# A change to a kernel

A Trainium2 kernel in Tile. Each change is traced through the code before it is run; then its result is given, and at the end why.

## The inputs

From the reference program:

~~~python
D_MODEL = 2048
BATCH = 1
SEQ = 256
DEPTH = 1
CHUNK = 64
Q_BLOCK = 128
D_CONV = D_MODEL // 2
D_ATTN = D_MODEL - D_CONV
N_HEADS = 8
HEAD_DIM = D_ATTN // N_HEADS // 2
V_DIM = 2 * HEAD_DIM
CONV_WIDTH = 31
N_GROUPS = 4
EXPERTS_PER_GROUP = 8
N_EXPERTS = N_GROUPS * EXPERTS_PER_GROUP
TOP_K = 2
D_EXPERT = 512
D_Q = N_HEADS * 2 * HEAD_DIM
D_V = N_HEADS * V_DIM
D_IN = 2 * D_CONV + 2 * D_Q + D_V
EPS = 1e-6
kernel_name = "hymba_conformer_diffattn_hiermoe_block"
_drawn_inputs = setup_inputs
def setup_inputs(seed: int = 0) -> dict:
    key = jax.random.key(seed)
    ks = jax.random.split(key, 24)
    nrm = lambda k, shape, s: jax.random.normal(k, shape, jnp.float32) * s
    L = DEPTH
    return {
        "x": nrm(ks[0], (BATCH, SEQ, D_MODEL), 1.0),
        "norm1_g": 1.0 + nrm(ks[1], (L, D_MODEL), 0.02),
        "w_in": nrm(ks[2], (L, D_MODEL, D_IN), D_MODEL ** -0.5),
        "conv_dw_kernel": nrm(ks[3], (L, CONV_WIDTH, D_CONV), CONV_WIDTH ** -0.5),
        "conv_dw_bias": nrm(ks[4], (L, D_CONV), 0.02),
        "conv_ln_g": 1.0 + nrm(ks[5], (L, D_CONV), 0.02),
        "conv_ln_b": nrm(ks[6], (L, D_CONV), 0.02),
        "q_norm_g": 1.0 + nrm(ks[7], (L, 2, HEAD_DIM), 0.02),
        "k_norm_g": 1.0 + nrm(ks[8], (L, 2, HEAD_DIM), 0.02),
        "lambda_q1": nrm(ks[9], (L, HEAD_DIM), 0.1),
        "lambda_k1": nrm(ks[10], (L, HEAD_DIM), 0.1),
        "lambda_q2": nrm(ks[11], (L, HEAD_DIM), 0.1),
        "lambda_k2": nrm(ks[12], (L, HEAD_DIM), 0.1),
        "subln_g": 1.0 + nrm(ks[13], (L, V_DIM), 0.02),
        "w_out": nrm(ks[14], (L, D_CONV + D_V, D_MODEL), (D_CONV + D_V) ** -0.5),
        "norm2_g": 1.0 + nrm(ks[15], (L, D_MODEL), 0.02),
        "w_group": nrm(ks[16], (L, D_MODEL, N_GROUPS), D_MODEL ** -0.5),
        "b_group": nrm(ks[17], (L, N_GROUPS), 0.01),
        "w_router": nrm(ks[18], (L, N_GROUPS, D_MODEL, EXPERTS_PER_GROUP), D_MODEL ** -0.5),
        "b_router": nrm(ks[19], (L, N_GROUPS, EXPERTS_PER_GROUP), 0.01),
        "w_gate": nrm(ks[20], (L, N_EXPERTS, D_MODEL, D_EXPERT), D_MODEL ** -0.5),
        "w_up": nrm(ks[21], (L, N_EXPERTS, D_MODEL, D_EXPERT), D_MODEL ** -0.5),
        "w_down": nrm(ks[22], (L, N_EXPERTS, D_EXPERT, D_MODEL), D_EXPERT ** -0.5),
    }
def setup_inputs(seed=0):
    import zlib
    import numpy as np
    out = dict(_drawn_inputs(seed))
    spreads = {}
    factors = {'conv_ln_g': 7.878,
     'lambda_q1': 2.862,
     'lambda_k1': 4.396,
     'b_group': 26.112,
     'b_router': 15.378,
     'conv_ln_b': 6.842,
     'q_norm_g': 5.19,
     'k_norm_g': 4.46,
     'lambda_k2': 3.823,
     'subln_g': 7.346,
     'norm2_g': 3.041}
    for name, (base, spread) in spreads.items():
        noise = np.random.default_rng([zlib.crc32(name.encode()), seed]).standard_normal(out[name].shape)
        drawn = base * np.exp(spread * noise) if base else spread * noise
        out[name] = __import__('jax').numpy.asarray(drawn.astype(out[name].dtype))
    for name, factor in factors.items():
        out[name] = (out[name] * factor).astype(out[name].dtype)
    return out
~~~

## The kernel

This version passes the check below. Parts that the changes do not touch are left out, as marked.

~~~python
import math
from contextlib import ExitStack
import concourse.bass as bass
import concourse.tile as tile
from concourse import mybir
from concourse.bass import ds
from concourse._compat import with_exitstack
F32 = mybir.dt.float32
F32R = mybir.dt.float32r
BF = mybir.dt.bfloat16
I32 = mybir.dt.int32
U32 = mybir.dt.uint32
AF = mybir.ActivationFunctionType
ALU = mybir.AluOpType
AX = mybir.AxisListType
EPS = 1e-6
S, D = 256, 2048
NT = 2
# ... lines 19 to 25 stand in the diff
D_IN = 5120
C = 64
# ... lines 28 to 40 stand in the diff
OFF, _o = {}, 0
for _n, _w in _COLS:
    OFF[_n] = (_o, _o + _w)
# ... lines 44 to 46 left out
def block_kernel(ctx, tc, x, xT, par, w_in, w_out, w_gu, w_dn, out):
    nc = tc.nc
    cst = ctx.enter_context(tc.tile_pool(name="cst", bufs=1))
    wp = ctx.enter_context(tc.tile_pool(name="wp", bufs=1))
    def unit(i, shape, dt=F32):
        return wp.tile(shape, dt, name=f"u{i}")
# ... lines 53 to 60 left out
    def P(n):
        a, b = OFF[n]
        return pr[:, a:b]
    XT, XH, XL, RING, CY, OT, QZ = (0, 1), (2, 3), (4, 5), (6, 7, 0, 1), (8, 9), (10, 11), (12, 13)
    HB, CACC, KT, VT, SP, ACC = 14, 15, 16, 17, (18, 19, None), OT
# ... lines 66 to 71 left out
    win = [unit(IN_UNITS[i], [128, 2048]) for i in range(4)]
    for q in range(4):
        nc.sync.dma_start(xT_s[q // 2][:, 4 * (q % 2):4 * (q % 2) + 4], xTv[:, 4 * q:4 * q + 4])
        for p in range(2):
# ... lines 76 to 82 stand in the diff
                   allow_small_or_imprecise_dtypes=True)
    ident = cst.tile([128, 128], F32, name="ident")
    nc.vector.tensor_scalar(ident, jp, 0.0, None, op0=ALU.is_equal)
    before = cst.tile([128, 128], BF, name="before")
    nc.vector.tensor_scalar(before, jp, 0.0, None, op0=ALU.is_gt)
    ones_b = cst.tile([128, 128], BF, name="ones_b")
    nc.vector.memset(ones_b, 1.0)
    mean_w = cst.tile([128, 128], F32, name="mean_w")
    nc.vector.memset(mean_w, 1.0 / DC)
    slots = cst.tile([128, C], F32, name="slots")
    nc.gpsimd.iota(slots, pattern=[[1, C]], base=1, channel_multiplier=0,
                   allow_small_or_imprecise_dtypes=True)
    back = cst.tile([128, NT, EPG], F32, name="back")
    nc.gpsimd.iota(back, pattern=[[0, NT], [1, EPG]], base=-EPG, channel_multiplier=0,
# ... lines 97 to 108 stand in the diff
        return i, pbank.tile([128, 512], F32, name=f"b{i}")
    def tmp(shape=(128, 512)):
        i = free_tmps.pop(0)
# ... lines 112 to 120 stand in the diff
        nc.scalar.activation(h, ssq, AF.Sqrt, bias=eps_c, scale=1.0 / n)
        nc.vector.reciprocal(y, h)
        newton(y, v, h, nc.vector)
        return y
    def rstd_bits(ssq, n, y, name, eng):
        shape = [128, ssq.shape[1]]
        v, h = sm.tile(shape, F32, name=name + "v"), sm.tile(shape, F32, name=name + "h")
        i = sm.tile(shape, I32, name=name + "i")
        eng.tensor_scalar(v, ssq, 1.0 / n, EPS, op0=ALU.mult, op1=ALU.add)
        nc.vector.tensor_scalar(i, v.bitcast(I32), 1, None, op0=ALU.logical_shift_right)
        nc.vector.tensor_scalar(y.bitcast(I32), i, -1.0, float(0x5F3759DF), op0=ALU.mult, op1=ALU.add)
        for _ in range(3):
# ... lines 133 to 183 stand in the diff
        while not done():
            vector_phase(IDLE, IDLE)
            tensor_phase(0)
            now += 1
            k += 1
            assert k < 1000, [(u["p"], u["n"]) for u in units]
    xh = [unit(i, [128, 8, S], F32R) for i in XH]
    xl = [unit(i, [128, 8, S], F32R) for i in XL]
    def split_x(kb):
        g, i, k = pr[:, kb:kb + 1], kb // 8, kb % 8
        nc.scalar.activation(xh[i][:, k], xT_s[i][:, k], AF.Copy, scale=g)
        nc.vector.scalar_tensor_tensor(xl[i][:, k], xT_s[i][:, k], g, xh[i][:, k].bitcast(F32),
                                       op0=ALU.mult, op1=ALU.subtract)
    rstd1 = cst.tile([128, NT], F32, name="rstd1")
# ... lines 198 to 218 stand in the diff
        for k in range(2):
            nc.vector.scalar_tensor_tensor(ljunk, lam[:, 2 * k], 1.0, lam[:, 2 * k + 1],
                                           op0=ALU.mult, op1=ALU.mult, accum_out=ldot[:, k:k + 1])
        free_tmps.append(i)
# ... lines 223 to 227 left out
        nc.vector.tensor_scalar(qg[:, 1:2], P("sg"), 1.0 - LAM_INIT, None, op0=ALU.mult)
        wrv = P("wr").rearrange("p (k c) -> p k c", k=KB)
        nc.gpsimd.tensor_tensor(wrv, wrv, P("g2")[:, :, None].to_broadcast([128, KB, 36]), op=ALU.mult)
    hb, cacc = unit(HB, [128, 8, S]), unit(CACC, [128, 8, S])
    qz = [unit(i, [128, NH, S]) for i in QZ]
    kT, vt = unit(KT, [128, NH, S]), unit(VT, [128, NT, 1024])
# ... lines 234 to 236 left out
    conv_left = [8 * TAPS]
    def conv_tap(b, j):
        conv_left[0] -= 1
        d = TAPS - 1 - j
        if d == 0:
            nc.vector.tensor_scalar(cacc[:, b], hb[:, b], ck[:, b, j:j + 1], P("cb")[:, b:b + 1],
                                    op0=ALU.mult, op1=ALU.add)
        else:
            nc.vector.scalar_tensor_tensor(cacc[:, b, d:], hb[:, b, :S - d], ck[:, b, j:j + 1],
                                           cacc[:, b, d:], op0=ALU.mult, op1=ALU.add)
# ... lines 247 to 308 stand in the diff
        b0, tp = bank()
        for b in range(4):
# ... lines 311 to 365 stand in the diff
    def attend(t, g, s, st):
        nk = t + 1
# ... lines 368 to 374 stand in the diff
            v = ps.rearrange("p (h k) -> p h k", k=K)
            for j in range(nh):
# ... lines 377 to 402 stand in the diff
        for j in range(nh):
# ... lines 404 to 422 stand in the diff
            h = h0 + j
            o = st["po"][1][:, (s * nh + j) * 128:(s * nh + j + 1) * 128]
            for kt in range(nk):
                nc.tensor.matmul(o, av[:, j, kt], vt[:, kt, h * VD:(h + 1) * VD],
# ... lines 427 to 458 stand in the diff
    ssq2 = cst.tile([128, NT, 4], F32, name="ssq2")
    wr0 = OFF["wr"][0]
# ... lines 461 to 487 stand in the diff
                             start=kb == 0, stop=kb == KB - 1)
        free_tmps.append(i)
    steps = []
# ... lines 491 to 495 left out
    at = 0
# ... lines 497 to 510 left out
    def split(j):
        key, lhs, _, k, _, _, _ = steps[j]
# ... lines 513 to 526 left out
        if k == 1 and streams:
            name, u, src = streams.pop(0)
            wts[name] = stream(u, src)
# ... lines 530 to 542 stand in the diff
                    rl = [bank()[1] for _ in range(NT)]
                lhs = (cy["h"], cy["l"]) if lhs == "c" else (ot["h"], ot["l"])
            if j == 0:
# ... lines 546 to 561 left out
            for k2 in range(2):
                for t in range(NT):
                    ts = slice(t * 128, (t + 1) * 128)
# ... lines 565 to 573 left out
            if pk[0] == "in":
                kind, half = ORDER[pk[1]]
                gen = {"c": gated, "q": queries, "k": keys, "v": values}[kind](half, ps[pk])
                acts[kind, half] = start(gen, 1, lambda: "n1" in acts and acts["n1"]["end"] and acts["sc"]["end"])
                if kind == "v":
                    g = half
                    for t in range(NT):
                        st = {}
                        subs = [start(attend(t, g, s, st), 2 + g, lambda g=g: all(
# ... lines 583 to 596 stand in the diff
        return v.to_broadcast([128, NT, n])
    sst = cst.tile([128, NT], F32, name="sst")
    nc.vector.tensor_reduce(sst, ssq2, axis=AX.X, op=ALU.add)
    rstd2 = rstd_act(sst, D, [cst.tile([128, NT], F32, name="r2" + x) for x in "vyh"])
# ... lines 601 to 606 left out
    nc.vector.tensor_reduce(gm, gl, axis=AX.X, op=ALU.max)
    nc.vector.tensor_tensor(geq, gl, bc(gm, NG), op=ALU.is_equal)
    nc.vector.tensor_tensor(geq, geq, back[:, :, :NG], op=ALU.mult)
    nc.vector.tensor_reduce(gf, geq, axis=AX.X, op=ALU.min)
# ... lines 611 to 624 left out
    A = small(NE, "A", BF)
    nc.vector.tensor_tensor(A.rearrange("p t (g e) -> p t g e", g=NG), goh4,
                            a8[:, :, None, :].to_broadcast([128, NT, NG, EPG]), op=ALU.mult)
    cnt = bank()[1]
    nc.tensor.matmul(cnt[:, 0:NE], before, A[:, 0], start=True, stop=True)
    nc.tensor.matmul(cnt[:, NE:2 * NE], ones_b, A[:, 0], start=True, stop=False)
# ... lines 631 to 636 stand in the diff
    W = small(NE, "W")
    cmaxi = cst.tile([128, 1], I32, name="cmaxi")
    def combine_weights():
        cmax = cst.tile([128, 1], F32, name="cmax")
        nc.vector.tensor_reduce(cmax, cnt[:, 2 * NE:3 * NE], axis=AX.X, op=ALU.max)
        nc.vector.tensor_copy(cmaxi, cmax)
        gd, ge, gs, gw = small(NG, "gd"), small(NG, "ge"), small(1, "gs"), small(1, "gw")
        nc.vector.tensor_tensor(gd, gl, bc(gm, NG), op=ALU.subtract)
        nc.scalar.activation(ge, gd, AF.Exp)
        nc.vector.tensor_reduce(gs, ge, axis=AX.X, op=ALU.add)
        nc.vector.reciprocal(gw, gs)
        dm, ex, e1, r1, w1, w2 = (small(1, "dm"), small(1, "ex"), small(1, "e1"), small(1, "r1"),
                                  small(1, "w1"), small(1, "w2"))
        nc.vector.tensor_tensor(dm, top[:, :, 1:2], top[:, :, 0:1], op=ALU.subtract)
        nc.scalar.activation(ex, dm, AF.Exp)
        nc.vector.tensor_scalar(e1, ex, 1.0, None, op0=ALU.add)
        nc.vector.reciprocal(r1, e1)
        nc.vector.tensor_tensor(w1, r1, gw, op=ALU.mult)
        nc.vector.tensor_tensor(w2, w1, ex, op=ALU.mult)
        c8, d8 = small(EPG, "c8"), small(EPG, "d8")
        nc.vector.tensor_tensor(c8, oh1, bc(w1, EPG), op=ALU.mult)
        nc.vector.tensor_tensor(d8, oh2, bc(w2, EPG), op=ALU.mult)
        nc.vector.tensor_tensor(c8, c8, d8, op=ALU.add)
# ... lines 660 to 672 stand in the diff
    def dispatch_g(cols):
        dg = ek.tile([128, NT, 2, C], F32, name="dg", bufs=1)
        for t in range(NT):
# ... lines 676 to 678 left out
        return dg
    def dispatch_s(cols):
        dw = ek.tile([128, NT, 2, C], F32, name="dw", bufs=1)
        for t in range(NT):
# ... lines 683 to 703 stand in the diff
                for g in range(2):
                    nc.tensor.matmul(gu[64 * g:64 * g + 64], tT[:, kb, i * C:(i + 1) * C], w[:, k2, g],
                                     start=kb == 0, stop=kb == KB - 1, skip_group_check=True)
        hid = ek.tile([128, DE], F32, name="hid", bufs=2)
        nc.scalar.activation(hid[64:128], gu[0:64], AF.Silu)
        nc.vector.tensor_tensor(hid[0:64], hid[64:128], gu[64:128], op=ALU.mult)
        return hid
    def flip_hidden(hid):
        tp = tp_ps()
        tv = tp[:, :256].rearrange("p (f c) -> p f c", f=4)
# ... lines 714 to 725 left out
    def down(hTs, w):
        ps = mm_ps()
# ... lines 728 to 742 left out
    NP = NE // 2
    E_RING = [2, 3, 4, 5, 12, 13, 16, 17, 14, 15, 8, 9] + LATE
    chunks = {}
# ... lines 746 to 751 left out
        chunks[e, c] = stream(i, w_gu[e, c] if c < 8 else w_dn[e, c - 8])
# ... lines 753 to 767 left out
    dg = dispatch_g(cols(0))
    tT = ek.tile([128, KB, 2 * C], F32, name="tT")
    for p in range(NP):
        first, last = p == 0, p == NP - 1
        hids = []
# ... lines 773 to 788 stand in the diff
        pend = None
        for n in range(5):
            if n < 4:
# ... lines 792 to 798 stand in the diff
                    ns = slice((n - 1) * 512, n * 512)
                    for t in range(NT):
                        nc.sync.dma_start(ov[t][:, ns], acc[t][:, ns])
# ... lines 802 to 804 left out
    with tc.If(n_max > C):
        pe_ = cst.tile([128, 2, NT], F32, name="pe_")
        we_ = cst.tile([128, NT], F32, name="we_")
        with tc.For_i(0, NE, 1) as e:
            nc.vector.tensor_copy(we_, W[:, :, ds(e, 1)].rearrange("p t o -> p (t o)"))
            for i in range(2):
                nc.vector.tensor_scalar(pe_[:, i], pos[:, :, ds(e, 1)].rearrange("p t o -> p (t o)"),
                                        float((i + 1) * C), None, op0=ALU.subtract)
            with tc.For_i(0, (S - C + 2 * C - 1) // (2 * C), 1) as s:
                oc = [((lambda t, i=i: pe_[:, i, t:t + 1]), (lambda t: we_[:, t:t + 1])) for i in range(2)]
# ... lines 815 to 821 stand in the diff
                hTs = [flip_hidden(gate_up(tT, i, ch[:8])) for i in range(2)]
                for n in range(4):
                    scatter(down(hTs, [ch[8 + n]] * 2), dwT, acc, n)
                nc.vector.tensor_scalar(pe_, pe_, 2.0 * C, None, op0=ALU.subtract)
# ... lines 826 to 837 left out
        return np.repeat(v, 128, axis=0)
# ... lines 839 to 853 left out
    first = {"q": 8, "k": 12, "v": 16}
# ... lines 855 to 867 left out
def kernel(**inputs):
# ... lines 869 to 872 left out
    for name, a in zip(_INS, layout(**inputs)):
        arrays[f"in_{name}_dram"] = a
        args.append(nc.dram_tensor(f"in_{name}_dram", a.shape, mybir.dt.from_np(a.dtype),
                                   kind="ExternalInput").ap())
    args.append(nc.dram_tensor("out_0_dram", (S, D), F32, kind="ExternalOutput").ap())
# ... lines 878 to 881 left out
~~~

## The check

Each version is built for the chip and then run in the instruction-level simulator with its race detector on. The run must end, and the outputs must be finite and agree with the reference within bounds. A version can fail by a data race, a semaphore race, a deadlock, NaN or inf, wrong values, a read of memory that it has not written, or a refusal by the build. The simulator fills memory that was never written with NaN and refuses most reads of bytes that still belong to an earlier tile. Tile gives a tile its slot at its first write; tiles of one tag take their slots in the order in which the code first writes them, while other ready work may be reordered; a deadlock over slots is found when the kernel is built. The race detector takes semaphore waits and drains, with what follows from them, as order. Queue order serves between TensorE's matmuls and transposes, except in the row-tile case below; on another engine it does not order a compute instruction's write after an earlier compute instruction's read, whatever the distance. It also counts as data races, when nothing orders them, two engines on one PSUM bank and 32-partition quadrant, reads included; two matmuls from different row tiles of one tiling mode into one bank and quadrant; and two Pool instructions in which different Q7 cores both read or both write the same 16 partitions, the cores being counted from each operand's start partition. A wait on an engine's compute instruction covers its earlier compute instructions. Most reads of SBUF or PSUM bytes last written under another tensor's name are refused, padding included.

## Change 1, to the kernel above

~~~diff
--- before.py
+++ after.py
@@ -19,7 +19,7 @@
 KB = D // 128
 DC = 1024
 TAPS = 31
-ORDER = [("c", 0), ("c", 1), ("c", 2), ("q", 0), ("k", 0), ("v", 0), ("q", 1), ("k", 1), ("v", 1), ("c", 3)]
+ORDER = [('c', 0), ('c', 1), ('c', 2), ('k', 0), ('k', 1), ('q', 0), ('c', 3), ('v', 0), ('q', 1), ('v', 1)]
 NH, HD, VD = 8, 64, 128
 NE, NG, EPG = 32, 4, 8
 DE = 512
@@ -28,13 +28,13 @@
 LAM_INIT = 0.8 - 0.6 * math.exp(-0.3 * 0)
 NEG = -1.0e30
 OUT_RING = 2
-PACE_A, PACE_V = 1.6, 1.5
+PACE_A, PACE_V = 1.3, 1.25
 PARTS = (0, 1, "c")
-LAG_P, LAG_V = 1, 1
 TAP = 0.38
-IDLE = 1.5
+IDLE = 2.5
 SC_AT = 4
-SAVE, NTMP, NORM1_AT = 0.0, 6, 8
+WARM, WARM2 = 12, 3
+SAVE, NTMP, NORM1_AT = 0.0, 6, 5
 MANUAL = {mybir.EngineType.PE, mybir.EngineType.Activation, mybir.EngineType.DVE, mybir.EngineType.Pool}
 _COLS = [("g1", 16), ("g2", 16), ("lam", 4 * HD), ("qg", 1), ("kg", 1), ("sg", 1), ("rb", 36), ("cb", 8),
          ("lng", 8), ("lnb", 8), ("wr", KB * 36), ("ck", 8 * TAPS)]
@@ -76,7 +76,8 @@
             cs = slice(p * 1024, (p + 1) * 1024)
             nc.sync.dma_start(win[q][:, cs], w_in[q][:, cs])
     xs = cst.tile([128, NT, D], F32, name="xs")
-    nc.sync.dma_start(xs, x.rearrange("(t p) d -> p t d", p=128))
+    for t in range(NT):
+        nc.sync.dma_start(xs[:, t], x[t * 128:(t + 1) * 128])
     win += [stream(IN_UNITS[i], w_in[i]) for i in (4, 5)]
     jp = cst.tile([128, 128], F32, name="jp")
     nc.gpsimd.iota(jp, pattern=[[1, 128]], base=0, channel_multiplier=-1,
@@ -97,12 +98,13 @@
                    allow_small_or_imprecise_dtypes=True)
     place = cst.tile([128, NT, EPG], U32, name="place")
     nc.gpsimd.iota(place, pattern=[[0, NT], [1, EPG]], base=0, channel_multiplier=0)
+    dummy = cst.tile([128, 1], F32, name="dummy")
     eps_c = cst.tile([128, 1], F32, name="eps_c")
     nc.vector.memset(eps_c, EPS)
     front = ExitStack()
     wk = front.enter_context(tc.tile_pool(name="wk", bufs=2))
     sm = front.enter_context(tc.tile_pool(name="sm", bufs=2))
-    pbank = front.enter_context(tc.tile_pool(name="pbank", bufs=1, space=bass.MemoryType.PSUM))
+    pbank = ctx.enter_context(tc.tile_pool(name="pbank", bufs=1, space=bass.MemoryType.PSUM))
     free_banks, free_tmps = list(range(8)), list(range(NTMP))
     def bank():
         i = free_banks.pop(0)
@@ -112,9 +114,13 @@
         return i, wk.tile(list(shape), F32, name=f"t{i}", bufs=1)
     def newton(y, v, h, eng):
         eng.tensor_tensor(h, y, y, op=ALU.mult)
-        eng.tensor_tensor(h, h, v, op=ALU.mult)
-        eng.tensor_scalar(h, h, -0.5, 1.5, op0=ALU.mult, op1=ALU.add)
-        eng.tensor_tensor(y, h, y, op=ALU.mult)
+        if eng is nc.gpsimd:
+            eng.tensor_tensor(h, h, v, op=ALU.mult)
+            eng.tensor_scalar(h, h, -0.5, 1.5, op0=ALU.mult, op1=ALU.add)
+            eng.tensor_tensor(y, h, y, op=ALU.mult)
+        else:
+            eng.scalar_tensor_tensor(h, h, -0.5, v, op0=ALU.mult, op1=ALU.mult)
+            eng.scalar_tensor_tensor(y, h, 1.5, y, op0=ALU.add, op1=ALU.mult)
     def rstd_act(ssq, n, tiles):
         v, y, h = tiles
         nc.vector.tensor_scalar(v, ssq, 1.0 / n, EPS, op0=ALU.mult, op1=ALU.add)
@@ -133,51 +139,56 @@
             newton(y, v, h, eng)
         return y
     units, taps = [], []
-    room = [0.0, 0.0]
+    room = {"A": 0.0, "D": 0.0, "P": 0.0}
     now = 0
-    def start(gen, prio, ready=None):
-        u = {"g": gen, "p": prio, "ready": ready, "at": 0, "end": False}
+    def forward(u, kind):
+        u["ready"], u["at"] = None, 0
+        while True:
+            try:
+                u["n"] = next(u["g"])
+            except StopIteration:
+                u["end"] = True
+                units.remove(u)
+                return
+            if u["n"][0] == "W":
+                u["at"] = now + u["n"][1]
+            elif u["n"][0] == "C":
+                u["ready"] = u["n"][1]
+            else:
+                break
+        if kind and kind != u["n"][0] and not (u["n"][0] == "P" and u["quick"]):
+            u["at"] = max(u["at"], now + 1)
+    def start(gen, prio, ready=None, quick=False):
+        u = {"g": gen, "p": prio, "end": False, "quick": quick}
         units.append(u)
         units.sort(key=lambda x: x["p"])
-        u["n"] = next(gen)
+        forward(u, None)
+        u["ready"] = ready
         return u
-    def go(u):
-        kind = u["n"][0]
-        u["ready"] = None
-        try:
-            u["n"] = next(u["g"])
-        except StopIteration:
-            u["end"] = True
-            units.remove(u)
-            return
-        u["at"] = now + (LAG_P if kind == "P" else LAG_V if u["n"][0] == "P" else 0)
-        if u["n"][0] == "W":
-            u["at"] = max(u["at"], now + u["n"][1])
-            u["n"] = next(u["g"])
     def may(u, kind):
         return (not u["end"] and u["n"][0] == kind and u["at"] <= now
                 and (u["ready"] is None or u["ready"]()))
-    def vector_phase(a, v, fill=True):
-        room[0] = min(room[0], SAVE) + a
-        room[1] = min(room[1], SAVE) + v
-        spare = room[1] - sum(u["n"][2] for u in units if may(u, "V"))
-        while taps and spare > 0 and fill:
+    def fill(spare):
+        while taps and spare > 0:
             spare -= TAP
-            room[1] -= TAP
+            room["D"] -= TAP
             taps.pop(0)()
-        for u in list(units):
-            while (may(u, "V") and len(free_tmps) >= u["n"][3]
-                   and (room[0] > 0 or not u["n"][1]) and (room[1] > -TAP or not u["n"][2])):
-                room[0] -= u["n"][1]
-                room[1] -= u["n"][2]
-                go(u)
-        while taps and room[1] > 0 and fill:
-            room[1] -= TAP
-            taps.pop(0)()
+    def vector_phase(a, d):
+        room["A"] = min(room["A"], SAVE) + a + room["P"]
+        room["D"] = min(room["D"], SAVE) + d + room["P"]
+        room["P"] = 0.0
+        fill(room["D"] - sum(u["n"][1] for u in units if may(u, "D")))
+        for kind in "AD":
+            for u in list(units):
+                while may(u, kind) and len(free_tmps) >= u["n"][2] and room[kind] > -0.3:
+                    room[kind] -= u["n"][1]
+                    forward(u, kind)
+        fill(room["D"])
     def tensor_phase(keep):
         for u in list(units):
-            if may(u, "P") and len(free_banks) - u["n"][1] >= keep:
-                go(u)
+            while may(u, "P") and len(free_banks) - u["n"][1] >= keep:
+                room["P"] += u["n"][2]
+                forward(u, "P")
     def idle_until(done):
         nonlocal now
         k = 0
@@ -198,21 +209,15 @@
     nlam = cst.tile([128, 1], F32, name="nlam")
     qg = cst.tile([128, 2], F32, name="qg")
     def norm1():
-        ssq1 = sm.tile([128, NT, 4], F32, name="ssq1")
-        for t in range(NT):
-            for q in range(4):
-                yield "V", 0.6, 0, 1
-                i, junk = tmp()
-                nc.scalar.activation(junk, xs[:, t, q * 512:(q + 1) * 512], AF.Square,
-                                     accum_out=ssq1[:, t, q:q + 1])
-                free_tmps.append(i)
-        ss = sm.tile([128, NT], F32, name="ss1")
-        nc.vector.tensor_reduce(ss, ssq1, axis=AX.X, op=ALU.add)
-        rstd_bits(ss, D, rstd1, "n", nc.gpsimd)
-        yield "W", 2
-        yield "V", 0, 0, 0
+        ssq1 = sm.tile([128, NT], F32, name="ssq1")
+        yield "A", 1.9, 0
+        nc.scalar.activation(unit(KT, [128, D]), xs[:, 0], AF.Square, accum_out=ssq1[:, 0:1])
+        nc.vector.scalar_tensor_tensor(unit(VT, [128, D]), xs[:, 1], 1.0, xs[:, 1], op0=ALU.mult,
+                                       op1=ALU.mult, accum_out=ssq1[:, 1:2])
+        yield "D", 2.4, 0
+        rstd_bits(ssq1, D, rstd1, "n", nc.vector)
     def scalars():
-        yield "V", 0.2, 1.0, 1
+        yield "D", 1.0, 1
         lam = P("lam").rearrange("p (a d) -> p a d", a=4)
         i, ljunk = tmp((128, HD))
         ldot = sm.tile([128, 2], F32, name="ldot")
@@ -247,62 +252,80 @@
     def gated(n, ps):
         ys = []
         for t in range(NT):
-            yield "V", 0.35, 0.4, 2
-            (i, y), (k, sg) = tmp((128, 256)), tmp((128, 256))
-            nc.scalar.activation(sg, ps[t][1][:, 256:], AF.Sigmoid, scale=rstd1[:, t:t + 1])
-            nc.vector.scalar_tensor_tensor(y, ps[t][1][:, :256], rstd1[:, t:t + 1], sg,
+            yield "A", 0.4, 1
+            ys.append(tmp((128, 256)))
+            nc.scalar.activation(ys[t][1], ps[t][1][:, 256:], AF.Sigmoid, scale=rstd1[:, t:t + 1])
+        for t in range(NT):
+            yield "D", 0.4, 0
+            y = ys[t][1]
+            nc.vector.scalar_tensor_tensor(y, ps[t][1][:, :256], rstd1[:, t:t + 1], y,
                                            op0=ALU.mult, op1=ALU.mult)
-            free_tmps.append(k)
             free_banks.append(ps[t][0])
-            ys.append((i, y))
-        yield "P", 1
+        yield "P", 1, 0.44
         b0, tp = bank()
         tv = tp.rearrange("p (b t) -> p b t", b=2)
         for t, (i, y) in enumerate(ys):
             for b in range(2):
                 nc.tensor.transpose(tv[:, b, t * 128:(t + 1) * 128], y[:, b * 128:(b + 1) * 128], ident)
             free_tmps.append(i)
-        yield "V", 0.5, 0, 0
+        yield "A", 0.6, 0
         nc.scalar.activation(hb[:, 2 * n:2 * n + 2], tv, AF.Copy)
         free_banks.append(b0)
         for j in range(TAPS - 1, -1, -1):
             for b in (2 * n, 2 * n + 1):
                 taps.append(lambda b=b, j=j: conv_tap(b, j))
-    cy, ot = {}, {}
+    cy, ot, acts = {}, {}, {}
     def conv_norm():
-        yield "P", 1
+        yield "P", 1, 2.6
         b0, mu = bank()
-        for b in range(8):
-            nc.tensor.matmul(mu[:, :S], mean_w, cacc[:, b], start=b == 0, stop=b == 7)
+        for b in range(6):
+            nc.tensor.matmul(mu[:, :S], mean_w, cacc[:, b], start=b == 0, stop=False)
+        yield "C", lambda: conv_left[0] == 0
+        yield "P", 0, 0.9
+        for b in range(6, 8):
+            nc.tensor.matmul(mu[:, :S], mean_w, cacc[:, b], start=False, stop=b == 7)
+        yield "D", 2.2, 4
         for g in range(4):
-            yield "V", 0.55, 0.55, 0
             c2 = cacc[:, 2 * g:2 * g + 2]
             nc.vector.tensor_tensor(c2, c2, mu[:, None, :S].to_broadcast([128, 2, S]), op=ALU.subtract)
         free_banks.append(b0)
-        b1 = None
+        sqs = [tmp((128, 2, S)) for _ in range(4)]
+        yield "A", 2.2, 0
+        nc.scalar.activation(dummy, eps_c, AF.Sqrt)
         for g in range(4):
-            yield "V", 0.55, 0, 1
-            i, sq = tmp((128, 2, S))
-            nc.scalar.activation(sq, cacc[:, 2 * g:2 * g + 2], AF.Square)
-            yield "P", int(b1 is None)
-            if b1 is None:
-                b1, var = bank()
+            nc.scalar.activation(sqs[g][1], cacc[:, 2 * g:2 * g + 2], AF.Square)
+        yield "P", 1, 3.5
+        b1, var = bank()
+        for g in range(4):
             for b in range(2):
-                nc.tensor.matmul(var[:, :S], mean_w, sq[:, b], start=g + b == 0, stop=g + b == 4)
-            free_tmps.append(i)
-        yield "V", 1.6, 2.0, 3
+                nc.tensor.matmul(var[:, :S], mean_w, sqs[g][1][:, b], start=g + b == 0, stop=g + b == 4)
+            free_tmps.append(sqs[g][0])
+        yield "A", 1.0, 3
         ts = [tmp((128, S)) for _ in range(3)]
-        cr = rstd_act(var[:, :S], 1.0, [t for _, t in ts])
+        v, cr, h = [t for _, t in ts]
+        nc.scalar.activation(h, var[:, :S], AF.Sqrt, bias=eps_c)
+        nc.scalar.activation(dummy, eps_c, AF.Silu)
+        yield "D", 2.0, 0
+        nc.vector.tensor_scalar(v, var[:, :S], EPS, None, op0=ALU.add)
+        nc.vector.reciprocal(cr, h)
+        newton(cr, v, h, nc.vector)
         free_banks.append(b1)
+        free_tmps.append(ts[0][0])
+        free_tmps.append(ts[2][0])
         cy["h"], cy["l"] = [unit(i, [128, 8, S], F32R) for i in CY]
-        for b in range(8):
-            yield "V", 0.65, 0.65, 0
+        for g in range(4):
+            acts["cy", g] = start(conv_out(g, cr), 0)
+    def conv_out(g, cr):
+        c2, gs = cacc[:, 2 * g:2 * g + 2], slice(2 * g, 2 * g + 2)
+        yield "D", 0.6, 0
+        nc.vector.tensor_tensor(c2, c2, cr[:, None].to_broadcast([128, 2, S]), op=ALU.mult)
+        yield "A", 1.2, 0
+        for b in range(2 * g, 2 * g + 2):
             yv = cacc[:, b]
-            nc.vector.tensor_tensor(yv, yv, cr, op=ALU.mult)
             nc.scalar.activation(yv, yv, AF.Silu, scale=P("lng")[:, b:b + 1], bias=P("lnb")[:, b:b + 1])
-            nc.scalar.activation(cy["h"][:, b], yv, AF.Copy)
-            nc.vector.tensor_tensor(cy["l"][:, b], yv, cy["h"][:, b].bitcast(F32), op=ALU.subtract)
-        free_tmps.extend(i for i, _ in ts)
+        nc.scalar.activation(cy["h"][:, gs], c2, AF.Copy)
+        yield "D", 0.6, 0
+        nc.vector.tensor_tensor(cy["l"][:, gs], c2, cy["h"][:, gs].bitcast(F32), op=ALU.subtract)
     esum = cst.tile([128, NT, 2, NH], F32, name="esum")
     rq = cst.tile([128, 2, NT, 4, 2], F32, name="rqs")
     def turn(y, ys):
@@ -311,55 +334,60 @@
             nc.tensor.transpose(tp[:, b * 128:(b + 1) * 128], y[:, b * 128:(b + 1) * 128], ident)
         free_tmps.append(ys)
         return b0, tp.rearrange("p (b t) -> p b t", b=4)
-    def squares(ps, ssq, t):
+    def squares(ps, ssq, scale):
         i, sq = tmp()
-        nc.scalar.activation(sq, ps, AF.Square, scale=rstd1[:, t:t + 1])
-        nc.vector.tensor_reduce(ssq[:, 8 * t:8 * t + 8], sq.rearrange("p (h d) -> p h d", d=HD),
-                                axis=AX.X, op=ALU.add)
+        w = 512 // ssq.shape[1]
+        for j in range(ssq.shape[1]):
+            c = slice(j * w, (j + 1) * w)
+            nc.scalar.activation(sq[:, c], ps[:, c], AF.Square, scale=scale(j), accum_out=ssq[:, j:j + 1])
         free_tmps.append(i)
     def queries(half, ps):
         ssq = sm.tile([128, NT * 8], F32, name="qs")
         hs = slice(4 * half, 4 * half + 4)
-        for t in range(NT):
-            yield "V", 0.5, 0, 1
+        ys = []
+        for t in range(NT):
+            yield "A", 2.9, 2
             i, y = tmp()
             nc.scalar.activation(y, ps[t][1], AF.Copy, scale=rstd1[:, t:t + 1])
-            yield "V", 0.55, 0.6, 1
-            squares(ps[t][1], ssq, t)
+            squares(ps[t][1], ssq[:, 8 * t:8 * t + 8], lambda j: rstd1[:, t:t + 1])
             free_banks.append(ps[t][0])
-            yield "P", 1
+            if t == 1:
+                rstd_bits(ssq, HD, rq[:, half].rearrange("p t h r -> p (t h r)"), "k", nc.gpsimd)
+            yield "P", 1, 0.44
             b0, tv = turn(y, i)
-            yield "V", 0.7, 0, 0
+            yield "A", 1.1, 0
             for r in range(2):
                 p = slice(64 * r, 64 * r + 64)
                 nc.scalar.activation(qz[r][p, hs, t * 128:(t + 1) * 128], tv[p], AF.Copy, scale=qg[p, 0:1])
             free_banks.append(b0)
-        rstd_bits(ssq, HD, rq[:, half].rearrange("p t h r -> p (t h r)"), "k", nc.gpsimd)
     def keys(half, ps):
         ssq = sm.tile([128, NT * 8], F32, name="qs")
         hs = slice(4 * half, 4 * half + 4)
         for t in range(NT):
-            yield "V", 0.55, 0.6, 1
-            squares(ps[t][1], ssq, t)
+            yield "A", 2.3, 1
+            squares(ps[t][1], ssq[:, 8 * t:8 * t + 8], lambda j: rstd1[:, t:t + 1])
         rk = rstd_bits(ssq, HD, sm.tile([128, NT * 8], F32, name="rk"), "k", nc.gpsimd)
         yield "W", 2
         ys = []
         for t in range(NT):
-            yield "V", 0, 0.65, 1
-            i, y = tmp()
-            nc.vector.scalar_tensor_tensor(y.rearrange("p (h d) -> p h d", d=HD),
+            yield "D", 0.65, 1
+            ys.append(tmp())
+            nc.vector.scalar_tensor_tensor(ys[t][1].rearrange("p (h d) -> p h d", d=HD),
                                            ps[t][1].rearrange("p (h d) -> p h d", d=HD), rstd1[:, t:t + 1],
                                            rk[:, 8 * t:8 * t + 8, None].to_broadcast([128, 8, HD]),
                                            op0=ALU.mult, op1=ALU.mult)
             free_banks.append(ps[t][0])
-            yield "P", 1
-            b0, tv = turn(y, i)
-            yield "V", 0.5, 0, 0
-            nc.scalar.activation(kT[:, hs, t * 128:(t + 1) * 128], tv, AF.Copy, scale=P("kg"))
-            free_banks.append(b0)
+        tvs = []
+        for t in range(NT):
+            yield "P", 1, 0.44
+            tvs.append(turn(ys[t][1], ys[t][0]))
+        for t in range(NT):
+            yield "A", 0.6, 0
+            nc.scalar.activation(kT[:, hs, t * 128:(t + 1) * 128], tvs[t][1], AF.Copy, scale=P("kg"))
+            free_banks.append(tvs[t][0])
     def values(half, ps):
         for t in range(NT):
-            yield "V", 0.5, 0, 0
+            yield "A", 0.6, 0
             nc.scalar.activation(vt[:, t, half * 512:(half + 1) * 512], ps[t][1], AF.Copy,
                                  scale=rstd1[:, t:t + 1])
             free_banks.append(ps[t][0])
@@ -368,7 +396,7 @@
         K = nk * 128
         nh = 4 // nk
         h0 = 4 * g + s * nh
-        yield "P", 2
+        yield "P", 2, 0.9
         pv = []
         for r in range(2):
             b0, ps = bank()
@@ -377,26 +405,29 @@
                 nc.tensor.matmul(v[:, j], qz[r][:, h0 + j, t * 128:(t + 1) * 128], kT[:, h0 + j, 0:K],
                                  start=True, stop=True)
             pv.append((b0, v))
+        nm = sm.tile([128, 2, 2, 4], F32, name="nm", bufs=4)
+        for r in range(2):
+            yield "D", 1.0, 0
+            b0, v = pv[r]
+            nc.vector.memset(v[0:64, :, K - 64:K], NEG)
+            nc.vector.tensor_reduce(nm[:, r, 0, :nh], v, axis=AX.X, op=ALU.max, negate=True)
+            nc.vector.tensor_tensor(nm[:, r, 1, :nh], nm[:, r, 0, :nh], rq[:, g, t, s * nh:s * nh + nh, r],
+                                    op=ALU.mult)
         pe = []
         for r in range(2):
-            yield "V", 0.25 * nh + 0.45, 0.8, 1
+            yield "A", 0.25 * nh + 0.6, 2 - r
             b0, v = pv[r]
-            nc.vector.memset(v[0:64, :, K - 64:K], NEG)
-            nm = sm.tile([128, 2, 4], F32, name="nm")
-            nc.vector.tensor_reduce(nm[:, 0, :nh], v, axis=AX.X, op=ALU.max, negate=True)
-            nc.vector.tensor_tensor(nm[:, 1, :nh], nm[:, 0, :nh], rq[:, g, t, s * nh:s * nh + nh, r], op=ALU.mult)
             i, p = tmp()
             pp = p.rearrange("p (h k) -> p h k", k=K)
             for j in range(nh):
-                nc.scalar.activation(pp[:, j], v[:, j], AF.Exp, bias=nm[:, 1, j:j + 1],
+                nc.scalar.activation(pp[:, j], v[:, j], AF.Exp, bias=nm[:, r, 1, j:j + 1],
                                      scale=rq[:, g, t, s * nh + j, r:r + 1],
                                      accum_out=esum[:, t, r, h0 + j:h0 + j + 1])
             free_banks.append(b0)
             pe.append((i, pp))
-        yield "W", 1
-        yield "V", 0, 1.0, 0
+        yield "D", 1.4, 0
         (i0, p0), (i1, p1) = pe
-        c = sm.tile([128, 2, 4], F32, name="c")
+        c = sm.tile([128, 2, 4], F32, name="c", bufs=4)
         nc.vector.reciprocal(c[:, 0, :nh], esum[:, t, 1, h0:h0 + nh])
         nc.vector.scalar_tensor_tensor(c[:, 1, :nh], c[:, 0, :nh], nlam, esum[:, t, 0, h0:h0 + nh],
                                        op0=ALU.mult, op1=ALU.mult)
@@ -404,19 +435,22 @@
             nc.vector.scalar_tensor_tensor(p0[:, j], p1[:, j], c[:, 1, j:j + 1], p0[:, j],
                                            op0=ALU.mult, op1=ALU.add)
         free_tmps.append(i1)
-        yield "P", 1
+        if s == t:
+            st["rs0"] = sm.tile([128, 4], F32, name="rs0", bufs=4)
+            nc.vector.reciprocal(st["rs0"], esum[:, t, 0, 4 * g:4 * g + 4])
+        yield "P", 1, 0.44
         b0, tp = bank()
         tv = tp.rearrange("p (h k q) -> p h k q", k=nk, q=128)
         for j in range(nh):
             for kt in range(nk):
                 nc.tensor.transpose(tv[:, j, kt], p0[:, j, kt * 128:(kt + 1) * 128], ident)
         free_tmps.append(i0)
-        yield "V", 0.5, 0, 1
+        yield "A", 0.6, 1
         i, at = tmp()
         nc.scalar.activation(at, tp, AF.Copy)
         free_banks.append(b0)
         av = at.rearrange("p (h k q) -> p h k q", k=nk, q=128)
-        yield "P", int("po" not in st)
+        yield "P", int("po" not in st), 0.9
         if "po" not in st:
             st["po"] = bank()
         for j in range(nh):
@@ -427,32 +461,27 @@
                                  start=kt == 0, stop=kt == nk - 1)
         free_tmps.append(i)
     def attend_norm(t, g, st):
-        yield "V", 1.0, 1.3, 1
+        yield "A", 1.4, 1
         b0, po = st["po"]
         if not ot:
             ot["h"], ot["l"] = [unit(i, [128, NH, S], F32R) for i in OT]
-        rs0 = sm.tile([128, 4], F32, name="rs0")
-        nc.vector.reciprocal(rs0, esum[:, t, 0, 4 * g:4 * g + 4])
-        i, sq = tmp()
         ssq = sm.tile([128, 4], F32, name="os")
-        for j in range(4):
-            hd = slice(j * VD, (j + 1) * VD)
-            nc.scalar.activation(sq[:, hd], po[:, hd], AF.Square, scale=rs0[:, j:j + 1],
-                                 accum_out=ssq[:, j:j + 1])
-        free_tmps.append(i)
+        rs0 = st["rs0"]
+        squares(po, ssq, lambda j: rs0[:, j:j + 1])
         ro = rstd_bits(ssq, VD, sm.tile([128, 4], F32, name="oy"), "o", nc.gpsimd)
         yield "W", 2
-        yield "V", 0, 0.7, 1
+        yield "D", 0.8, 1
         nc.vector.tensor_tensor(ro, ro, rs0, op=ALU.mult)
         i, ob = tmp()
         nc.vector.tensor_tensor(ob.rearrange("p (h d) -> p h d", h=4), po.rearrange("p (h d) -> p h d", h=4),
                                 ro[:, :, None].to_broadcast([128, 4, VD]), op=ALU.mult)
         free_banks.append(b0)
-        yield "P", 1
+        yield "P", 1, 0.44
         b0, tv = turn(ob, i)
-        yield "V", 0.5, 0.65, 0
         hs, ts = slice(4 * g, 4 * g + 4), slice(t * 128, (t + 1) * 128)
+        yield "A", 0.6, 0
         nc.scalar.activation(ot["h"][:, hs, ts], tv, AF.Copy, scale=qg[:, 1:2])
+        yield "D", 0.65, 0
         nc.vector.scalar_tensor_tensor(ot["l"][:, hs, ts], tv, qg[:, 1:2], ot["h"][:, hs, ts].bitcast(F32),
                                        op0=ALU.mult, op1=ALU.subtract)
         free_banks.append(b0)
@@ -461,27 +490,34 @@
     rl = []
     def add_part(n, ps):
         for t in range(NT):
-            yield "V", 0, 0.6, 0
+            yield "D", 0.65, 0
             hv = xs[:, t, n * 512:(n + 1) * 512]
             nc.vector.tensor_tensor(hv, hv, ps[t][1], op=ALU.add)
             free_banks.append(ps[t][0])
+    def square_h(n, t):
+        yield "AD"[t], 0.65, 1
+        hv, ssq = xs[:, t, n * 512:(n + 1) * 512], ssq2[:, t, n:n + 1]
+        i, junk = tmp()
+        if t == 0:
+            nc.scalar.activation(junk, hv, AF.Square, accum_out=ssq)
+        else:
+            nc.vector.scalar_tensor_tensor(junk, hv, 1.0, hv, op0=ALU.mult, op1=ALU.mult, accum_out=ssq)
+        free_tmps.append(i)
     def finish(n, t, ps):
-        yield "V", 0.6, 0.6, 1
+        yield "D", 0.65, 0
         hv = xs[:, t, n * 512:(n + 1) * 512]
         nc.vector.tensor_tensor(hv, hv, ps[1], op=ALU.add)
         free_banks.append(ps[0])
-        i, junk = tmp()
-        nc.scalar.activation(junk, hv, AF.Square, accum_out=ssq2[:, t, n:n + 1])
-        free_tmps.append(i)
-        yield "P", 1
+        start(square_h(n, t), 0)
+        yield "P", 1, 0.44
         b0, tp = bank()
         for b in range(4):
             nc.tensor.transpose(tp[:, b * 128:(b + 1) * 128], hv[:, b * 128:(b + 1) * 128], ident)
-        yield "V", 0.5, 0, 1
+        yield "A", 0.6, 1
         i, hT = tmp((128, 4, 128))
         nc.scalar.activation(hT, tp.rearrange("p (b t) -> p b t", b=4), AF.Copy)
         free_banks.append(b0)
-        yield "P", 0
+        yield "P", 0, 0.87
         for k4 in range(4):
             kb = 4 * n + k4
             nc.tensor.matmul(rl[t][:, :128], hT[:, k4], pr[:, wr0 + 36 * kb:wr0 + 36 * kb + 128],
@@ -530,13 +566,15 @@
     done = {}
     def evacuated(name):
         return name in done and done[name]["end"]
-    acts = {}
     ps = {}
-    with tc.manual_schedule(engines=MANUAL):
+    acts["cn"] = start(conv_norm(), 0, lambda: conv_left[0] < 31)
+    manual = ExitStack()
+    manual.enter_context(tc.manual_schedule(engines=MANUAL))
+    if True:
         for j, (key, lhs, kb0, k, pk, first, last) in enumerate(steps):
             if key[0] == "out":
-                need = [acts["cn"]] if lhs == "c" else [acts["n", t, lhs] for t in range(NT)]
-                idle_until(lambda: all(u["end"] for u in need))
+                need = [("cy", kb0 // 2)] if lhs == "c" else [("n", t, lhs) for t in range(NT)]
+                idle_until(lambda: all(u in acts and acts[u]["end"] for u in need))
                 if pk[1] == 2 and not rl:
                     if len(free_banks) < 5:
                         idle_until(lambda: len(free_banks) >= 5)
@@ -583,14 +621,18 @@
                             acts[x, g]["end"] for x in "qkv") and len(free_tmps) >= 3) for s in range(t + 1)]
                         acts["n", t, g] = start(attend_norm(t, g, st), 2 + g,
                                                 lambda subs=subs: all(u["end"] for u in subs))
-                if pk[1] == 9:
-                    acts["cn"] = start(conv_norm(), 5, lambda: conv_left[0] == 0 and "cn" in acts)
             elif pk[1] < 2:
                 start(add_part(pk[2], ps[pk]), 1)
             else:
                 for t in range(NT):
-                    start(finish(pk[2], t, ps[pk][t]), 1)
+                    start(finish(pk[2], t, ps[pk][t]), 1, quick=True)
+        nc.scalar.activation(dummy, eps_c, AF.Sqrt)
         idle_until(lambda: not units)
+    idle = bank()[1]
+    def keep_warm(n):
+        for _ in range(n):
+            nc.tensor.matmul(idle[:, :128], ident, ident, start=True, stop=True)
+    keep_warm(WARM)
     def small(n, name, dt=F32):
         return cst.tile([128, NT, n], dt, name=name)
     def bc(v, n):
@@ -631,6 +673,7 @@
     nc.tensor.matmul(cnt[:, NE:2 * NE], before, A[:, 1], start=False, stop=True)
     nc.tensor.matmul(cnt[:, 2 * NE:3 * NE], ones_b, A[:, 0], start=True, stop=False)
     nc.tensor.matmul(cnt[:, 2 * NE:3 * NE], ones_b, A[:, 1], start=False, stop=True)
+    keep_warm(WARM2)
     pos = small(NE, "pos")
     nc.vector.scalar_tensor_tensor(pos, cnt[:, :2 * NE].rearrange("p (t e) -> p t e", t=NT), 1.0, A,
                                    op0=ALU.add, op1=ALU.mult)
@@ -660,13 +703,17 @@
         nc.vector.tensor_tensor(W.rearrange("p t (g e) -> p t g e", g=NG), goh4,
                                 c8[:, :, None, :].to_broadcast([128, NT, NG, EPG]), op=ALU.mult)
     front.close()
-    psum = ctx.enter_context(tc.tile_pool(name="psum", bufs=2, space=bass.MemoryType.PSUM))
+    rest = free_banks + [i for i in range(8) if i not in free_banks]
+    uses = {"tp": rest[:2], "mm": rest[2:6], "sc": rest[6:]}
+    def ps_of(use):
+        uses[use].append(uses[use].pop(0))
+        return pbank.tile([128, 512], F32, name=f"b{uses[use][-1]}")
     def mm_ps():
-        return psum.tile([128, 512], F32, name="mm", bufs=4)
+        return ps_of("mm")
     def tp_ps():
-        return psum.tile([128, 512], F32, name="tp", bufs=2)
+        return ps_of("tp")
     def sc_ps():
-        return psum.tile([128, 512], F32, name="sc", bufs=2)
+        return ps_of("sc")
     ek = ctx.enter_context(tc.tile_pool(name="ek", bufs=1))
     acc = None
     g2v = P("g2")
@@ -683,21 +730,20 @@
             for i, (pc, wc) in enumerate(cols):
                 nc.vector.tensor_scalar(dw[:, t, i], slots, pc(t), wc(t), op0=ALU.is_equal, op1=ALU.mult)
         return dw
-    def gather(dg, tT, g):
+    def gather(dg, tT, k0, n):
         tp = tp_ps()
-        tv = tp.rearrange("p (k c) -> p k c", k=4)
-        for k4 in range(4):
-            kb = 4 * g + k4
+        tv = tp[:, :n * 128].rearrange("p (k c) -> p k c", k=n)
+        for k in range(n):
             for t in range(NT):
-                nc.tensor.matmul(tv[:, k4], xs[:, t, kb * 128:(kb + 1) * 128],
+                nc.tensor.matmul(tv[:, k], xs[:, t, (k0 + k) * 128:(k0 + k + 1) * 128],
                                  dg[:, t].rearrange("p i c -> p (i c)"), start=t == 0, stop=t == 1)
-        nc.vector.tensor_tensor(tT[:, 4 * g:4 * g + 4], tv,
-                                g2v[:, 4 * g:4 * g + 4, None].to_broadcast([128, 4, 2 * C]), op=ALU.mult)
+        nc.vector.tensor_tensor(tT[:, k0:k0 + n], tv,
+                                g2v[:, k0:k0 + n, None].to_broadcast([128, n, 2 * C]), op=ALU.mult)
     def gate_up(tT, i, chunks, before_chunk=None):
         gu = mm_ps()
         for c in range(8):
-            if before_chunk is not None and c % 2 == 0:
-                before_chunk(c // 2)
+            if before_chunk is not None:
+                before_chunk(c)
             w = chunks[c].rearrange("p (k g f) -> p k g f", g=2, k=2)
             for k2 in range(2):
                 kb = 2 * c + k2
@@ -773,16 +819,23 @@
         for i in range(2):
             load_more(8)
             e = 2 * p + i
-            hids.append(gate_up(tT, i, [chunks[e, c] for c in range(8)],
-                                (lambda c: gather(dg, tT, c)) if first and i == 0 else None))
             if first and i == 0:
-                combine_weights()
+                gather(dg, tT, 0, 2)
+                gather(dg, tT, 2, 2)
+                def between(c):
+                    if 1 <= c < 7:
+                        gather(dg, tT, 2 * c + 2, 2)
+                    if c == 4:
+                        combine_weights()
+            hids.append(gate_up(tT, i, [chunks[e, c] for c in range(8)], between if first and i == 0 else None))
+            if first and i == 0:
+                manual.close()
         dwT = flip_weights(dispatch_s(cols(p)))
         if not last:
             dg = dispatch_g(cols(p + 1))
             tT = ek.tile([128, KB, 2 * C], F32, name="tT")
             for g in range(2):
-                gather(dg, tT, g)
+                gather(dg, tT, 4 * g, 4)
         hTs = [flip_hidden(h) for h in hids]
         if first:
             acc = [unit(k, [128, D]) for k in ACC]
@@ -792,7 +845,7 @@
                 load_more(2)
                 y = down(hTs, [chunks[2 * p + i, 8 + n] for i in range(2)])
                 if not last and n in (1, 2):
-                    gather(dg, tT, n + 1)
+                    gather(dg, tT, 4 * n + 4, 4)
             if pend is not None:
                 scatter(pend, dwT, base, n - 1)
                 if last:
@@ -815,7 +868,7 @@
                 dg, dw = dispatch_g(oc), dispatch_s(oc)
                 tT = ek.tile([128, KB, 2 * C], F32, name="tT")
                 for g in range(4):
-                    gather(dg, tT, g)
+                    gather(dg, tT, 4 * g, 4)
                 ch = [stream(E_RING[c], w_gu[ds(e, 1), c].rearrange("o p c -> (o p) c")) for c in range(8)]
                 ch += [stream(E_RING[8 + c], w_dn[ds(e, 1), c].rearrange("o p c -> (o p) c")) for c in range(4)]
                 dwT = flip_weights(dw)
~~~

### Trace

**Step 1. Hunks in order.**
- ORDER is permuted; PACE_A/PACE_V/IDLE/NORM1_AT are retuned; LAG_P/LAG_V go, WARM/WARM2 come.
- `xs` is loaded by two DMAs.
- `dummy` [128,1] joins `cst`; `pbank` moves from `front` to `ctx`.
- `newton` gets a fused DVE form.
- The generator driver is rewritten: kinds "A", "D", "P", "W", "C", and `room` becomes a dict.
- `norm1` writes junk into tags u16 (KT) and u17 (VT).
- `gated`, `conv_norm`, new `conv_out`, `squares`, `queries`, `keys`, `values`, `attend`, `attend_norm`, `finish` and new `square_h` are re-cut. `nm`, `c`, `rs0` get bufs=4.
- `conv_norm` starts before the loop; the "out" steps with `lhs == "c"` wait on `("cy", kb0 // 2)`.
- The manual schedule runs through the first `gate_up`; `keep_warm` uses a bank `idle`.
- The `psum` pool is replaced by rotations over `pbank` names.
- `gather` takes `(k0, n)`; `combine_weights` moves inside the first `gate_up`.

**Step 2. Constants and newton.** ORDER still holds c 0–3 and q, k, v 0–1 once each, with c in rising order. Fused: h = y·y, then (h·-0.5)·v, then (h+1.5)·y, which equals y(1.5 − 0.5vy²). The Pool branch keeps the old form. The two `xs` DMAs cover both t slices.

**Step 3. Driver.** Tuples are (kind, cost, tmps) for A/D and ("P", banks, cost). `vector_phase` reads `n[1]` as cost and `n[2]` as tmps; `tensor_phase` reads `n[1]` as banks and adds `n[2]` to `room["P"]`. These agree. A "W" or "C" is consumed inside `forward`, which then breaks on a real kind. `start` sets `ready` after the first `forward`; no generator begins with "C", so nothing is lost. Calls of `vector_phase` in left-out lines cannot be checked.

**Step 4. norm1 junk in u16 and u17.** `kT, vt = unit(KT...), unit(VT...)` are called before the junk tiles. Which takes the slot first? The first write decides. `keys` and `values` start only when `acts["n1"]["end"]` holds, so the junk is written earlier. Sizes match: 2048·4 = 8·256·4 = 8192 bytes. The junk has no reader, and every kT/vt range that attention reads is rewritten under its own name. `ssq1[:, 0:1]` comes from ScalarE and `ssq1[:, 1:2]` from VectorE before `rstd_bits(ssq1, ...)`.

**Step 5. conv_norm's early mean.** It is ready at `conv_left[0] < 31`, so at most 30 taps of 248 remain. Taps are FIFO, and the last group (n=3, b=6,7) has 62, so blocks 0–5 are finished in code order. The first matmuls read b=0..5. The rest come after `yield "C", lambda: conv_left[0] == 0`, with `start=False` into the same bank. `b0` is still held, so no other tile clears that group's bits.

Then `sqs` takes 4 tmps, returned after the variance matmuls; `ts` takes 3. v = var+EPS and cr = 1/sqrt(var+EPS) match the refinement. Is `cr` freed too soon? Only `ts[0]` and `ts[2]` are returned. The `cr` tmp stays reserved, so `conv_out` reads it intact and five tmps remain. The largest later demand is `attend`'s three.

**Step 6. conv_out and the out steps.** Each g multiplies, applies Silu to two blocks, then writes `cy["h"][:, gs]` and `cy["l"][:, gs]`. An out step with `lhs == "c"` requires `("cy", kb0 // 2)` ended. That suffices if a step reads two blocks from kb0; `for k2 in range(2)` supports this, but the definition of kb0 is left out.

**Step 7. q and k.** `squares` uses w = 512//8 = 64 for q/k and 512//4 = 128 for attention; each accumulator column is written once. "qs" has two buffers and four users. Could three be live with the third written before the first's last read, which manual order would turn into a deadlock? k0's two A steps follow each other without delay and come before k1 in the list. q0 needs more tmps than k1, and q1 comes three ORDER entries later. At most two are open. In `queries`, rstd runs only at t==1, after both halves of ssq.

**Step 8. attend's rs0.** `if s == t` takes the reciprocal of all four columns `esum[:, t, 0, 4g:4g+4]`, yet for t=1 sub s=1 writes only two. Are those of s=0 written by then? The two subs are adjacent in `units`, with s=0 first, the same ready test, and equal bank and tmp needs at every step. s=1's first exp needs 2 tmps, while s=0's second needs 1, so s=1 cannot pass. Both exps of s=0 therefore come before s=1's D step. `rs0` has four users and four buffers; `c` lives within one step. A live `nm` holds at least one bank, and list order normally keeps one attend between its exps, so a fifth live `nm` is not reached in practice.

**Step 9. finish and square_h.** For n = 0..3, t=0 writes `ssq2` on ScalarE and t=1 on VectorE. `idle_until(lambda: not units)` waits for the children, since they sit in `units`, before `sst` is reduced.

**Step 10. PSUM renaming.** Two `rl` banks, `idle` and `cnt` are outside `free_banks`, leaving four if the left-out routing lines take none. So tp = two free banks, and mm = two free then two held. The first `mm_ps()` returns rest[2], a free bank. `combine_weights` reads `cnt` at c==4, before any held bank is rewritten in code. Later reuse is a new tile of the same tag with bufs=1, which waits for the old one's readers. `idle` is never read. The "sc" banks are first taken after that too, as far as printed.

Pool nesting: `pbank` is PSUM, while `wk` and `sm` are SBUF and close before `ek` opens, so SBUF stays last-in first-out.

**Step 11. First gate_up under manual order.** Gathers at 0 and 2 run before it; c=1 gathers 4, c=3 gathers 8, c=6 gathers 14. Chunk c reads kb 2c and 2c+1: c=0 reads 0,1, c=3 reads 6,7 (gathered at c=2), c=7 reads 14,15. All 16 are written first. tp alternates two banks, each evacuated by VectorE in code order, so PE never waits on later work. `combine_weights` writes W before `dispatch_s(cols(p))`. The other call sites become `(4*g, 4)` and `(4*n+4, 4)`, covering n=1→8 and n=2→12.

**Step 12. PSUM neighbours.** In conv_norm, ScalarE reads `var` and then VectorE reads the same bank. In `attend_norm`, ScalarE and VectorE both read `tv`. PSUM collisions count reads against reads, per the Trainium skill's PSUM page. Tile orders same-bank accesses within one tensor, and `ot["l"]` also depends on `ot["h"]`.

**Step 13. Weighing.** No printed line shows a fault. Remaining risks are a tmp or bank stall in the driver that cannot be run in full by hand, the unseen kb0, and the manual region spanning `front.close()`. The riskiest new access is `rs0` reading all of esum's columns, closed by the ordering of the adjacent subs and `yield "A", 0.25 * nh + 0.6, 2 - r`. The forecast is a pass.

Verdict before the run: it passes the check (chance of passing: 79 in 100).

### Result

The version passed the check.

## Why change 1 passed

A near version was refused by the build:

~~~text
ValueError: I-1106: Engine Pool is invalid for TensorScalarPtr instruction. Must be DVE. A scalar_tensor_tensor runs only on the Vector engine (DVE), and the compiler refuses the program. Use nc.vector.scalar_tensor_tensor
  line 142, in forward: u["n"] = next(u["g"])
  line 349, in queries: rstd_bits(ssq, HD, rq[:, half].rearrange("p t h r -> p (t h r)"), "k", nc.gpsimd)
  line 133, in rstd_bits: newton(y, v, h, eng)
  line 116, in newton: eng.scalar_tensor_tensor(h, h, -0.5, v, op0=ALU.mult, op1=ALU.mult)
~~~

From that version to this one (the hunks that bear on the fault; 16 others are left out):

~~~diff
--- before.py
+++ after.py
@@ -114,6 +115,11 @@
     def newton(y, v, h, eng):
         eng.tensor_tensor(h, y, y, op=ALU.mult)
-        eng.scalar_tensor_tensor(h, h, -0.5, v, op0=ALU.mult, op1=ALU.mult)
-        eng.scalar_tensor_tensor(y, h, 1.5, y, op0=ALU.add, op1=ALU.mult)
+        if eng is nc.gpsimd:
+            eng.tensor_tensor(h, h, v, op=ALU.mult)
+            eng.tensor_scalar(h, h, -0.5, 1.5, op0=ALU.mult, op1=ALU.add)
+            eng.tensor_tensor(y, h, y, op=ALU.mult)
+        else:
+            eng.scalar_tensor_tensor(h, h, -0.5, v, op0=ALU.mult, op1=ALU.mult)
+            eng.scalar_tensor_tensor(y, h, 1.5, y, op0=ALU.add, op1=ALU.mult)
     def rstd_act(ssq, n, tiles):
         v, y, h = tiles
~~~

The likeliest break is engine legality inside `newton`, which both engines use. `queries`, `keys` and `attend_norm` pass `nc.gpsimd` through `rstd_bits`, while `norm1` and `rstd_act` use `nc.vector`. The near version ran `eng.scalar_tensor_tensor(h, h, -0.5, v, ...)` for either engine. Its build stopped with `I-1106`: engine Pool is invalid, "Must be DVE". The printed stack names the caller in `queries`; `keys` and `attend_norm` make the same kind of call, but no run shows them refused. The deciding rule, that a scalar_tensor_tensor runs only on the Vector engine, comes from the message.

In this version `if eng is nc.gpsimd:` sends Pool to two `tensor_tensor` multiplies around a `tensor_scalar`, the form the earlier passing kernel used on Pool. Only the `else` branch keeps the two fused instructions, which then run on DVE. Both branches compute y(1.5 − 0.5vy²), so values are unaffected by the split.

The build refusal came before any simulation of the near version, so its other lines were not run. The pass supports the other re-cut parts of this version together; it does not isolate them, and it shows nothing about a chip.

The trace in hindsight. The forecast was right. Step 2 touched the decisive place: "The Pool branch keeps the old form". It checked the algebra but never listed which callers pass `nc.gpsimd`, nor asked whether Pool accepts the fused instruction.

Step 8 is false in "equal bank and tmp needs at every step": the last tensor step yields `int("po" not in st)`, which is 1 before the first sub takes the bank and 0 afterwards. That step comes after the reciprocal that reads `esum` into `rs0`, so its conclusion stands.

The pass settles the doubts over a driver stall and the manual region spanning `front.close()` for the tested build. Step 6 rested on the left-out meaning of `kb0`, and step 10 on left-out lines taking no banks.

To carry over. When a helper that takes the engine as an argument is rewritten with a fused instruction, list every engine its callers pass and check that instruction on each. Here `scalar_tensor_tensor` is refused on Pool.
